# A change to a kernel

A Trainium2 kernel in Tile. Each change is traced through the code before it is run; then its result is given, and at the end why.

## The inputs

From the reference program:

~~~python
D_MODEL = 1024
BATCH = 1
SEQ = 512
DEPTH = 1
CHUNK = 64
SSD_EXPAND = 2
SSD_INNER = SSD_EXPAND * D_MODEL
SSD_HEADDIM = 64
SSD_HEADS = SSD_INNER // SSD_HEADDIM
SSD_GROUPS = 4
SSD_STATE = 128
SSD_CONV = 4
SSD_XBC = SSD_INNER + 2 * SSD_GROUPS * SSD_STATE
SSD_CHUNK = CHUNK
ATT_HEADS = 16
ATT_HEADDIM = 64
ATT_LATENT = 256
IDX_HEADS = 8
IDX_HEADDIM = 64
TOPK_MAX = 256
Q_BLOCK = 128
REL_BUCKETS = 32
REL_MAX_DIST = 128
D_FF = 2816
FFN_CONV = 3
DN_ALPHA = (2.0 * DEPTH) ** 0.25
DN_BETA = (8.0 * DEPTH) ** -0.25
LN_EPS = 1e-5
kernel_name = "hybrid_ssd_dsa_gated_deepnorm_block"
~~~

The reference program's inputs, by name, type and shape:

~~~text
x: float32 [1, 512, 1024]
ln_in_g: float32 [1024]
ln_in_b: float32 [1024]
w_in: float32 [1, 1024, 9064]
ssd_conv_w: float32 [1, 4, 3072]
ssd_conv_b: float32 [1, 3072]
ssd_dt_bias: float32 [1, 32]
ssd_A_log: float32 [1, 32]
ssd_D: float32 [1, 32]
ssd_norm_g: float32 [1, 2048]
att_kv_norm_g: float32 [1, 256]
att_w_uk: float32 [1, 16, 256, 64]
att_w_uv: float32 [1, 16, 256, 64]
idx_k_norm_g: float32 [1, 64]
idx_k_norm_b: float32 [1, 64]
rel_bias: float32 [32, 16]
w_br_ssd: float32 [1, 2048, 1024]
w_br_att: float32 [1, 1024, 1024]
w_out: float32 [1, 1024, 1024]
ln1_g: float32 [1, 1024]
ln1_b: float32 [1, 1024]
ffn_w_up: float32 [1, 1024, 5632]
ffn_conv_w: float32 [1, 3, 5632]
ffn_conv_b: float32 [1, 5632]
ffn_w_down: float32 [1, 2816, 1024]
ln2_g: float32 [1, 1024]
ln2_b: float32 [1, 1024]
~~~

## The kernel

This version passes the check below. Parts that the changes do not touch are left out, as marked.

~~~python
import itertools
import math
import numpy as np
import concourse.bass as bass
from concourse import mybir
from concourse._compat import with_exitstack
F32 = mybir.dt.float32
F32R = mybir.dt.float32r
AF = mybir.ActivationFunctionType
OP = mybir.AluOpType
PSUM = bass.MemoryType.PSUM
DRAM = bass.MemoryType.DRAM
P = 128
T = 512
NT = T // P
D = 1024
KD = D // P
NG = 4
NH = 32
FF = 2816
KF = FF // P
AH = 16
NP = AH // 2
EPS = 1e-5
ALPHA = 2.0 ** 0.25
BIG = 1e30
TOPK = 128
UW = 384
ATT_GATES = 2
SSD_GATES = 2
UNITS_A = [n / 18 for n in (0, 1, 1, 4, 2)]
UNITS_B = [n / 18 for n in (1, 2, 2, 5)]
PAD = 72
NOSYNC = mybir.DependencyInfo(mybir.DependencyClass.NoSync, mybir.DependencyReason.DATA)
VECS = [("ln_in_g", KD), ("ln_in_b", KD), ("kv_g", 2), ("conv_w", 96), ("conv_b", 24), ("norm_g", 16),
        ("ln1_g", KD), ("ln1_b", KD), ("ffn_w", 132), ("ffn_b", 44)]
ROWS = [("dt_bias", NH), ("A_log", NH), ("idx_g", 64), ("idx_b", 64), ("D", NH)]
def _offsets(parts):
    o, out = 0, {}
    for name, n in parts:
        out[name] = slice(o, o + n)
        o += n
    return out, o
def bcast(ap, n, parts=P):
    return bass.AP(tensor=ap.tensor, offset=ap.offset, ap=[[0, parts], [1, n]])
def tok(i):
    return slice(i * P, (i + 1) * P)
def half_of2(h):
    return slice(h * D, (h + 1) * D)
def half_of(h):
    return slice(h * T, (h + 1) * T)
@with_exitstack
def block_kernel(ctx, tc, A, out):
    nc = tc.nc
    E = ctx.enter_context
    cst = E(tc.tile_pool(name="cst", bufs=1))
    sml = E(tc.tile_pool(name="sml", bufs=2))
    wrw = E(tc.tile_pool(name="wrw", bufs=4))
    whl = E(tc.tile_pool(name="whl", bufs=3))
    dram = E(tc.tile_pool(name="dram", bufs=1, space=DRAM))
    ps_ = E(tc.tile_pool(name="ps", bufs=1, space=PSUM))
    pad = E(tc.tile_pool(name="pad", bufs=1, side="right"))
    pad.tile([P, PAD], F32, name="pad")
    wk = E(tc.tile_pool(name="wk", bufs=1, side="right"))
    BUFS = {"k4": 2, "g4": 2, "xs": 8, "v": 6, "y8": 2, "m2": 11, "xd": 4, "cv": 3, "e2": 2, "tn": 4, "to": 2, "kl": 2}
    def wt(tag, shape, name, dtype=F32):
        return wk.tile(shape, dtype, name=name, tag=tag, bufs=BUFS[tag])
    spread = ["m2", "m2", "xd", "m2", "cv", "m2", "m2", "xd", "m2", "cv", "m2", "xd", "m2", "cv", "m2", "xd"]
    spr = [0]
    def w16(name):
        spr[0] += 1
        return wt(spread[spr[0] % 16], [P, T], name, F32R)
    def ct(shape, name, dtype=F32):
        return cst.tile(shape, dtype, name=name, tag=name)
    def st(shape, name):
        return sml.tile(shape, F32, name=name, tag=name)
    def ps(tag, bufs=1):
        return ps_.tile([P, T], F32, name="p" + tag, tag=tag, bufs=bufs)
    def acc_tile():
        return ps("acc", 3)
    def tr_tile():
        return ps("tr", 2)
    rot = [0]
    def any_tile(tags):
        rot[0] += 1
        return ps(tags[rot[0] % len(tags)])
    def v3(t, n=NT, m=P):
        return t[:, :n * m].rearrange("p (a b) -> p a b", a=n)
    def flat(t):
        return t.rearrange("p a b -> p (a b)")
    xt = []
    for i in range(NT):
        t = wt("k4" if i < 2 else "g4", [P, D], "x")
        nc.sync.dma_start(t, A["x"][tok(i)])
        xt.append(t)
    raws = [wrw.tile([P, D], F32, name="wraw", tag="wraw") for _ in range(4)]
# ... lines 97 to 124 left out
    def rsqrt_small(src, scale, eps, n, i=0):
        v = st([P, n], f"rs_v{n}_{i}")
        nc.vector.tensor_scalar(v, src, scale, eps, OP.mult, OP.add)
        y = st([P, n], f"rs_y{n}_{i}")
        last_pow[0] = nc.gpsimd.tensor_tensor(y, v, mhalf[:, :n], OP.pow)
        return y
    def split(hi, lo, src):
        nc.scalar.activation(hi, src, AF.Copy)
        return nc.vector.tensor_tensor(lo, src, hi.bitcast(F32), OP.subtract)
    def wload(src, ahead=400, dst=None):
        cols = src.shape[1]
        with tc.high_priority(offset=ahead):
            raw = wrw.tile([P, D], F32, name="wraw", tag="wraw")
            last_w[0] = nc.sync.dma_start(raw[:, :cols], src)
            if dst is None:
                hi = whl.tile([P, D], F32R, name="whi", tag="whi")
                lo = whl.tile([P, D], F32R, name="wlo", tag="wlo")
            else:
                hi, lo = dst
            nc.scalar.activation(hi[:, :cols], raw[:, :cols], AF.Copy)
# ... lines 145 to 147 left out
    def w_halves(name, s):
        with tc.high_priority(offset=400):
            raw = wrw.tile([P, D], F32, name="wraw", tag="wraw")
            last_w[0] = nc.sync.dma_start(raw, A[name][s])
            w = [[w16("wh") for _ in range(2)] for _ in range(2)]
            for h in range(2):
                split(w[0][h], w[1][h], raw[:, half_of(h)])
        return w
    def w_(name, s, **kw):
        return wload(A[name][s], **kw)
    last_pe, chain = [None], [False]
    def pe(ins):
        if chain[0] and last_pe[0] is not None:
            tc.add_manual_dep(ins, last_pe[0].name, NOSYNC, reason="order")
        last_pe[0] = ins
    def mm(p, a, b, start, stop):
        pe(nc.tensor.matmul(p, a, b, start=start, stop=stop).ins)
    def mm_t(p, a, b):
        pe(nc.tensor.transpose(p, a, b).ins)
    def mm3(p, w, ws, r, first, last):
        mm(p, w[0][:, ws], r[0], start=first, stop=False)
        mm(p, w[1][:, ws], r[0], start=False, stop=False)
        mm(p, w[0][:, ws], r[1], start=False, stop=last)
    def proj(p, w, rhs, off=0, m=P, part=None):
        n = len(rhs)
        for k in range(*(part or (0, n))):
            mm3(p, w, slice(off + k * m, off + (k + 1) * m), rhs[k], k == 0, k == n - 1)
    def proj_h(w, p=None):
        p = p or acc_tile()
        proj(p, w, hT)
        return p
    def tok_mm(p, x, w, i, h, first, last):
        for j, (a, b) in enumerate(((0, 0), (1, 0), (0, 1))):
            nc.tensor.matmul(p, x[a][:, tok(i)], w[b][h], start=first and j == 0, stop=last and j == 2)
    def halves(w):
        return [[t[:, half_of(h)] for h in range(2)] for t in w]
    def ln_stats(src, i=0):
        s = st([P, 2, 6], "ln_st")
        for j in range(2):
            nc.vector.bn_stats(s[:, j], src[:, half_of(j)])
        mv = st([P, 2], f"ln_mv{i % 4}")
        nc.vector.bn_aggr(mv, s)
        return mv, rsqrt_small(mv[:, 1:2], 1.0, EPS, 1, i)
    def rms_root(sqs, n):
        s4 = ps("b")
        for i in range(NT):
            for j, sq in enumerate(sqs):
                mm(s4[:, i:i + 1], sq[:, tok(i)], ones[:, 0:1], start=j == 0, stop=j == len(sqs) - 1)
        return rsqrt_small(s4[:, :NT], 1.0 / n, EPS, NT)
    def rms_bcast(r):
        rb = ps("c")
        for i in range(NT):
            mm_t(rb[:, tok(i)], r[:, i:i + 1].to_broadcast([P, P]), ident)
        return rb
    def steps(p, w, rhs, off=0):
        for k in range(len(rhs)):
            proj(p, w, rhs, off=off, part=(k, k + 1))
            if k < len(rhs) - 1:
                yield
    def stack_parts(even, odd, p, scale, cols):
        for dst, b in ((even, 0), (odd, 64)):
            src = p[b:b + 64, cols]
            nc.scalar.activation(dst[b:b + 64], src, AF.Copy, scale=scale)
            nc.vector.scalar_tensor_tensor(dst[64 - b:P - b], src, scale, dst[b:b + 64].bitcast(F32),
                                           OP.mult, OP.subtract)
    htok_d = dram.tile([P, NT, D], F32, name="htok_d")
    ac_d = dram.tile([NH, T], F32, name="ac_d")
    ea_d = dram.tile([NH, T], F32, name="ea_d")
    rb_d = dram.tile([AH, UW], F32, name="rb_d")
    rs_d = dram.tile([AH, P, UW], F32, name="rs_d")
    ga_d = dram.tile([KD, P, T], F32, name="ga_d")
    ms_c = tc.tile_pool(name="mssd", bufs=1)
    mssd = ms_c.__enter__().tile([P, KD, T], F32, name="mssd")
    kp_c = tc.tile_pool(name="keep", bufs=1)
    kp = kp_c.__enter__()
    hhi = kp.tile([P, KD, T], F32R, name="hhi")
    hlo = kp.tile([P, KD, T], F32R, name="hlo")
    hT = [(hhi[:, k], hlo[:, k]) for k in range(KD)]
    maskt = [kp.tile([P, P * (i + 1)], F32, name=f"mask{i}", tag=f"mask{i}") for i in range(NT)]
    ckhi = kp.tile([P, 2, T], F32R, name="ckhi")
    cklo = kp.tile([P, 2, T], F32R, name="cklo")
    ckn = [(ckhi[:, k], cklo[:, k]) for k in range(2)]
    SH = [P, NT, NH]
    dt, dts, acT, cd = [kp.tile(SH, F32, name=n, tag=n) for n in ("dt", "dts", "acT", "cd")]
    m8 = kp.tile([P, 8], F32, name="m8")
    nc.scalar.activation(st([P, 1], "warm"), ones[:, :1], AF.Copy)
    line = {}
    def put(eng, i):
        if eng in line:
            tc.add_manual_dep(i.ins, line[eng].name, NOSYNC, reason="order")
        line[eng] = i.ins
        return i
    V, S, G = "vector", "scalar", "gpsimd"
    rss, mvs, nms = [], [], []
    for i, t in enumerate(xt):
        s = st([P, 2, 6], f"x_st{i}")
        for j in range(2):
# ... lines 245 to 248 left out
        if i < 3:
            put(G, nc.gpsimd.tensor_scalar(v, mv[:, 1:2], 1.0, EPS, OP.mult, OP.add))
        else:
            put(V, nc.vector.tensor_scalar(v, mv[:, 1:2], 1.0, EPS, OP.mult, OP.add))
        last_pow[0] = put(G, nc.gpsimd.tensor_tensor(y, v, mhalf[:, :1], OP.pow))
# ... lines 254 to 256 left out
    whls = [[whl.tile([P, D], F32R, name=n, tag=n) for n in ("whi", "wlo")] for _ in range(2)]
    y8s = [flat(wt("y8", [P, 4, T], "wq", F32R)) for _ in range(2)]
    wq = [whls[0]] + [[y[:, half_of2(j)] for y in y8s] for j in range(2)] + [whls[1]]
    def small(t, ks=slice(0, KD)):
        return t.rearrange("p (k m) -> p k m", m=P)[:, ks, :104]
    def w_hi(j, ks=slice(0, KD)):
        a, b = (small(t, ks) if j == 0 else t for t in (wq[j][0], raws[j]))
        put(S, nc.scalar.activation(a, b, AF.Copy))
    def w_lo(j):
        a, b, c = (small(t) if j == 0 else t for t in (wq[j][1], raws[j], wq[j][0]))
        put(V, nc.vector.tensor_tensor(a, b, c.bitcast(F32), OP.subtract))
    chain[0] = True
    trs = [acc_tile() for _ in range(3)] + [tr_tile() for _ in range(2)] + [ps(t) for t in "abc"]
    def warm(n):
        for _ in range(n):
            mm(trs[7][:, 3 * P:], ones, ones, start=True, stop=True)
    warm(20)
    for i, t in enumerate(xt):
        if i < 3:
            put(S, nc.scalar.activation(t, t, AF.Identity, bias=nms[i], scale=rss[i]))
        else:
            for j in range(2):
                x_ = t[:, half_of(j)]
# ... lines 280 to 286 left out
    def evict(k):
        hfs[k] = wt("v", [P, T], "hf")
        g_, b_ = vec["ln_in_g"][:, k:k + 1], vec["ln_in_b"][:, k:k + 1]
        if k in (1, 3, 5):
            put(S, nc.scalar.activation(hfs[k], trs[k], AF.Identity, bias=b_, scale=g_))
        else:
            put(V, nc.vector.tensor_scalar(hfs[k], trs[k], g_, b_, OP.mult, OP.add))
    def h_hi(k):
        put(S, nc.scalar.activation(hhi[:, k], hfs[k], AF.Copy))
    def h_lo(k):
        put(V, nc.vector.tensor_tensor(hlo[:, k], hfs[k], hhi[:, k].bitcast(F32), OP.subtract))
# ... lines 298 to 308 left out
    h_lo(2)
    evict(3)
    h_hi(3)
    evict(6)
    h_lo(3)
    w_hi(0, slice(4, KD))
    w_lo(0)
    h_hi(4)
    h_lo(4)
    w_hi(2)
    evict(5)
    evict(7)
    for k in (5, 6, 7):
        h_hi(k)
        h_lo(k)
    w_hi(3)
    for j in range(1, 4):
        w_lo(j)
    accs = [acc_tile() for _ in range(3)]
    hTq = [(a[:, P:], b[:, P:]) for a, b in hT]
    TQ = T - P
    first = [(accs[0][:104], wq[0], 104, hT), (accs[1][:, :TQ], wq[1], P, hTq), (accs[2][:, :TQ], wq[2], P, hTq)]
    def his(j, *ks):
        p, w, m, r = first[j]
        for k in ks:
            for x_ in r[k]:
                mm(p, w[0][:, k * P:k * P + m], x_, start=k == 0 and x_ is r[k][0], stop=False)
    def los(j, *ks):
        p, w, m, r = first[j]
        for k in ks:
            mm(p, w[1][:, k * P:k * P + m], r[k][0], start=False, stop=k == KD - 1)
    his(0, 0, 1)
    his(1, 0, 1)
    for k in (2, 3):
        his(0, k)
        his(1, k)
    los(0, 0, 1, 2, 3)
    his(0, 4)
    his(1, 4)
    his(2, 0, 1, 2)
    his(0, 5)
    his(1, 5)
    his(2, 3, 4, 5)
    for k in (6, 7):
        for j in range(3):
            his(j, k)
    los(0, 4, 5, 6, 7)
    los(1, *range(KD))
    los(2, *range(KD))
    chain[0] = False
    for b in range(2):
        hs = slice(b * 64, (b + 1) * 64)
        nc.vector.tensor_copy(Dv[hs], row["D"][hs].rearrange("p (q b) -> p b q", b=2)[:, b])
    smallT = wt("m2", [104, T], "smallT")
    nc.scalar.activation(smallT, accs[0][:104], AF.Copy)
    qis = [wt("y8", [P, 4, T - P], "qi", F32R) for _ in range(2)]
    qi = [qis[h // 4][:, h % 4] for h in range(8)]
    for j in range(2):
        stack_parts(qi[2 * j], qi[2 * j + 1], accs[1 + j], 1.0, slice(0, TQ))
    for j in range(2, 4):
        p = any_tile("abc")
        proj(p[:, :TQ], wq[3] if j == 2 else w_("w_qi", j), hTq)
        stack_parts(qi[2 * j], qi[2 * j + 1], p, 1.0, slice(0, TQ))
    smt = wt("xs", [P, NT, 104], "smt")
    tr = v3(tr_tile(), NT, 104)
    for i in range(NT):
        nc.tensor.transpose(tr[:, i], smallT[:, tok(i)], ident[:104, :104])
    nc.vector.tensor_copy(smt, tr)
    sp1 = wt("m2", [P, T], "sp1")
    wi = sp1[:, 160:192].rearrange("p (a b) -> p a b", a=NT)
    nc.vector.tensor_scalar(wi, smt[:, :, 96:104], 8.0 ** -0.5 * 64.0 ** -0.5, None, OP.mult)
    ikey = [None, None]
    def index_keys():
        mv4 = sp1[:, 192:200].rearrange("p (a b) -> p a b", a=NT)
        for i in range(NT):
            s = st([P, 6], "kst")
            nc.vector.bn_stats(s, smt[:, i, :64])
            nc.vector.bn_aggr(mv4[:, i], s)
        rs4 = rsqrt_small(mv4[:, :, 1], 1.0, EPS, NT)
        kn = wt("xs", [P, NT, 2, 64], "kn")
        for i in range(NT):
            nc.vector.tensor_scalar(kn[:, i, 0], smt[:, i, :64], mv4[:, i, 0:1], rs4[:, i:i + 1],
                                    OP.subtract, OP.mult)
        K4 = [P, NT, 64]
        nc.vector.tensor_tensor(kn[:, :, 0], kn[:, :, 0], row["idx_g"][:, None, :].to_broadcast(K4), OP.mult)
        nc.vector.tensor_tensor(kn[:, :, 1], kn[:, :, 0], row["idx_b"][:, None, :].to_broadcast(K4), OP.add)
        nc.vector.tensor_copy(kn[:, :, 0], kn[:, :, 1])
        khi, klo = [wt("xs", [P, T], n, F32R) for n in ("khi", "klo")]
        ikey[:] = khi, klo
        tr = tr_tile()
        for i in range(NT):
            nc.tensor.transpose(tr[:, tok(i)], kn[:, i].rearrange("p a b -> p (a b)"), ident)
        split(khi, klo, tr)
    def scores():
        khi, klo = ikey
        nc.vector.memset(maskt[0], 0.0)
        nc.vector.memset(maskt[0][:64, 64:], BIG)
        for i in range(1, NT):
            K = P * (i + 1)
            S = maskt[i]
            for h in range(8):
                p = tr_tile()
                mm(p[:, :K], qi[h][:, tok(i - 1)], khi[:, :K], start=True, stop=False)
                mm(p[:, :K], qi[h][:, tok(i - 1)], klo[:, :K], start=False, stop=True)
                r = wt("v", [P, T], "rel")
                nc.scalar.activation(r[:, :K], p[:, :K], AF.Relu)
                if h == 0:
                    nc.vector.tensor_scalar(S, r[:, :K], wi[:, i, 0:1], None, OP.mult)
                else:
                    nc.vector.scalar_tensor_tensor(S, r[:, :K], wi[:, i, h:h + 1], S, OP.mult, OP.add)
                if h == 7:
                    nc.vector.memset(S[:64, K - 64:], -3.0e38)
                yield
    def decays():
        dt4 = wt("m2", [P, 4, NT, NH], "dt4")
        u, e, s, s2 = [dt4[:, c] for c in range(4)]
        a = sp1[:, :NT * NH].rearrange("p (a b) -> p a b", a=NT)
        nc.vector.tensor_tensor(u, smt[:, :, 64:96], row["dt_bias"][:, None, :].to_broadcast(SH), OP.add)
        nc.vector.scalar_tensor_tensor(e, u, -1.0, u, OP.mult, OP.max)
        nc.scalar.activation(e, e, AF.Exp, scale=-1.0)
        nc.vector.tensor_scalar(s, e, 2.0, None, OP.add)
        nc.vector.reciprocal(s, s)
        nc.vector.tensor_tensor(s, s, e, OP.mult)
        nc.vector.tensor_tensor(s2, s, s, OP.mult)
        nc.vector.tensor_scalar(e, s2, 1.0 / 15.0, None, OP.mult)
        for c in (13, 11, 9, 7, 5, 3):
            nc.vector.scalar_tensor_tensor(e, e, 1.0 / c, s2, OP.add, OP.mult)
        nc.vector.scalar_tensor_tensor(e, e, 1.0, s, OP.add, OP.mult)
        nc.vector.tensor_scalar(u, u, 0.0, None, OP.max)
        nc.vector.scalar_tensor_tensor(dt, e, 2.0, u, OP.mult, OP.add)
        eA = sp1[:, 128:160]
        with tc.issue_after(last_pow[0].ins):
            nc.gpsimd.tensor_tensor(eA, e_t, row["A_log"], OP.pow)
        nc.vector.scalar_tensor_tensor(a, dt, -1.0, eA[:, None, :].to_broadcast(SH), OP.mult, OP.mult)
        ar = wt("m2", [NH, T], "ar")
        p = ps("c")
        for c in range(NT):
            nc.tensor.matmul(p[:NH, tok(c)], a[:, c], upper, start=True, stop=True)
        nc.scalar.activation(ar, p[:NH], AF.Copy)
        nc.sync.dma_start(ac_d, ar)
        ear = wt("m2", [NH, T], "ear")
        nc.scalar.activation(ear, ar, AF.Exp)
        nc.sync.dma_start(ea_d, ear)
        p = ps("c")
        for c in range(NT):
            nc.tensor.transpose(p[:, c * NH:(c + 1) * NH], ar[:, tok(c)], ident[:NH, :NH])
        nc.vector.tensor_copy(flat(acT), p[:, :NT * NH])
        p = ps("c")
        nc.tensor.matmul(p[:, :NT * NH], lastrow, flat(acT), start=True, stop=True)
        nc.scalar.activation(flat(cd), p[:, :NT * NH], AF.Exp)
        nc.vector.tensor_tensor(flat(u), p[:, :NT * NH], flat(acT), OP.subtract)
        nc.scalar.activation(u, u, AF.Exp)
        nc.vector.tensor_tensor(dts, dt, u, OP.mult)
    def latents():
        ck = [wt("xs", [P, T], "ck") for _ in range(2)]
        cks = [wt("m2", [P, T], "cks") for _ in range(2)]
        for j in range(2):
            p = proj_h(w_("w_ckv", j))
            nc.scalar.activation(ck[j], p, AF.Copy)
            nc.scalar.activation(cks[j], p, AF.Square)
        rb = rms_bcast(rms_root(cks, 256))
        for j in range(2):
            nc.vector.scalar_tensor_tensor(ck[j], ck[j], vec["kv_g"][:, j:j + 1], rb, OP.mult, OP.mult)
            split(ckhi[:, j], cklo[:, j], ck[j])
    def select(i, after):
        S = maskt[i]
        for r in range(TOPK // 8):
            if r == 0:
                with tc.issue_after(after.ins):
                    nc.vector.max(out=m8, in_=S)
            else:
                nc.vector.max(out=m8, in_=S)
            nc.vector.match_replace(out=S, in_to_replace=m8, in_values=S, imm_value=-3.4e38)
        nc.vector.tensor_scalar(S, S, -3.2e38, BIG, OP.is_ge, OP.mult)
    cwb = ct([P, 120], "cwb")
    nc.vector.tensor_scalar(cwb, pvec[:, voff["conv_w"].start:voff["conv_b"].stop], 0.5, None, OP.mult)
    ngh = ct([P, 16], "ngh")
    nc.vector.tensor_scalar(ngh, vec["norm_g"], 0.5, None, OP.mult)
    def conv_silu(dst, p, c):
        y = wt("cv", [P, T], "cv")
        nc.scalar.activation(y, p, AF.Identity, bias=cwb[:, 96 + c:97 + c], scale=cwb[:, 72 + c:73 + c])
        for k in (2, 1, 0):
            d = 3 - k
            nc.vector.scalar_tensor_tensor(y[:, d:], p[:, :T - d], cwb[:, 24 * k + c:24 * k + c + 1],
                                           y[:, d:], OP.mult, OP.add)
        nc.scalar.activation(dst, y, AF.Tanh)
        nc.vector.scalar_tensor_tensor(dst, dst, 1.0, y, OP.add, OP.mult)
    def in_b(g):
        bc = wt("k4", [P, 2, T], "bc")
        sins[g] = {"BT": bc[:, 0], "CT": bc[:, 1], "xs": [], "core": [], "v": []}
        p = acc_tile()
        yield from steps(p, w_("w_xbc", 16 + g), hT)
        conv_silu(bc[:, 0], p, 16 + g)
        yield
    def in_c(g):
        p = acc_tile()
        yield from steps(p, w_("w_xbc", 20 + g), hT)
        conv_silu(sins[g]["CT"], p, 20 + g)
        yield
    def in_x(g, j):
        p = acc_tile()
        yield from steps(p, w_("w_xbc", 4 * g + j), hT)
        xj = wt("xs", [P, T], "xs")
        conv_silu(xj, p, 4 * g + j)
        sins[g]["xs"].append(xj)
        yield
    def in_z(g, j):
        p = acc_tile()
        yield from steps(p, w_("w_z", 4 * g + j), hT)
        zs = wt("m2", [P, T], "zs")
        nc.scalar.activation(zs, p, AF.Tanh, scale=0.5)
        nc.vector.scalar_tensor_tensor(zs, zs, 1.0, p, OP.add, OP.mult)
        sins[g]["z", j] = zs
        ssd_gate(g, j)
        yield
    def out_br(g, s):
        w = w_("w_br_ssd", 4 * g + s)
        for j in range(2):
            n = 2 * s + j
            p = acc_tile()
            yield from steps(p, w, sins[g]["y"], off=T * j)
            if g == 0:
                nc.scalar.activation(mssd[:, n], p, AF.Copy)
            else:
                nc.vector.tensor_tensor(mssd[:, n], mssd[:, n], p, OP.add)
            yield
    def out_ga(n):
        p = acc_tile()
        yield from steps(p, w_("w_ga", n), hT)
        sg = wt("m2", [P, T], "sga")
        nc.scalar.activation(sg, p, AF.Tanh, scale=0.5)
        nc.sync.dma_start(ga_d[n], sg)
        yield
    def ssd_b(g):
        tr = v3(tr_tile())
        for c in range(NT):
            mm_t(tr[:, c], sins[g]["BT"][:, tok(c)], ident)
        bt = sins[g]["bt"] = wt("m2", [P, NT, P], "bt")
        nc.scalar.activation(bt, tr, AF.Copy)
    def ssd_cb(g):
        s_ = sins[g]
        tr = v3(tr_tile())
        for c in range(NT):
            mm(tr[:, c], s_["BT"][:, tok(c)], s_["CT"][:, tok(c)], start=True, stop=True)
        cbm = s_["cbm"] = wt("m2", [P, NT, P], "cbm")
        nc.vector.tensor_tensor(cbm, tr, upper[:, None, :].to_broadcast([P, NT, P]), OP.mult)
    def ssd_x(g, j):
        s_ = sins[g]
        x_ = s_["xs"][j]
        h0 = 2 * (4 * g + j)
        G = wt("g4", [P, 2, NT, P], "G")
        nc.sync.dma_start(G.rearrange("p a c l -> p a (c l)"),
                          bass.AP(tensor=ac_d.tensor, offset=ac_d.offset + h0 * T,
                                  ap=[[0, P], [T, 2], [1, T]]))
        eaB = wt("e2", [P, T], "eaB")
        for b in range(2):
            nc.sync.dma_start(eaB[b * 64:(b + 1) * 64], bcast(ea_d[h0 + b:h0 + b + 1, :], T, 64))
        tr = v3(tr_tile())
        for c in range(NT):
            mm_t(tr[:, c], x_[:, tok(c)], ident)
        X4, X3 = [P, NT, 2, 64], [P, NT - 1, 2, 64]
        xd = wt("xd", X4, "xd")
        xdd = wt("xd", X3, "xdd")
        tr4 = tr.rearrange("p c (h d) -> p c h d", h=2)
        hs2 = slice(h0, h0 + 2)
        nc.vector.tensor_tensor(xdd, tr4[:, :NT - 1], dts[:, :NT - 1, hs2, None].to_broadcast(X3), OP.mult)
        nc.vector.tensor_tensor(xd, tr4, dt[:, :, hs2, None].to_broadcast(X4), OP.mult)
        s_["core", j] = [xd, xdd, G, eaB, None]
    def ssd_g(g, j, n):
        G = sins[g]["core", j][2]
        h, c0 = n // 2, n % 2 * 2
        q = 2 * (4 * g + j) + h
        for c in range(c0, c0 + 2):
            nc.scalar.activation(G[:, h, c], G[:, h, c], AF.Relu, bias=acT[:, c, q:q + 1], scale=-1.0)
        if n == 3:
            nc.scalar.activation(G, G, AF.Exp, scale=-1.0)
    def ssd_gm(g, j):
        G = sins[g]["core", j][2]
        nc.vector.tensor_tensor(G, G, sins[g]["cbm"][:, None].to_broadcast([P, 2, NT, P]), OP.mult)
    def ssd_s(g, j, bank):
        s_ = sins[g]
        xd, xdd, G, eaB, _ = s_["core", j]
        h0 = 2 * (4 * g + j)
        sp = v3(ps(bank), NT - 1)
        for c in range(NT - 1):
            mm(sp[:, c], s_["bt"][:, c], xdd[:, c].rearrange("p h d -> p (h d)"), start=True, stop=True)
        pv = wt("m2", [P, NT - 1, P], "pv")
        nc.scalar.activation(pv[:, 0], sp[:, 0], AF.Copy)
        for c in range(1, NT - 1):
            for h in range(2):
                hs = slice(h * 64, (h + 1) * 64)
                nc.vector.scalar_tensor_tensor(pv[:, c, hs], pv[:, c - 1, hs],
                                               cd[:, c, h0 + h:h0 + h + 1], sp[:, c, hs],
                                               OP.mult, OP.add)
        s_["core", j][4] = pv
    def ssd_y(g, j):
        s_ = sins[g]
        xd, xdd, G, eaB, pv = s_["core", j]
        yo = ps("b")
        for c in range(1, NT):
            mm(yo[:, tok(c)], pv[:, c - 1], s_["CT"][:, tok(c)], start=True, stop=True)
        nc.vector.tensor_tensor(eaB[:, P:], yo[:, P:], eaB[:, P:], OP.mult)
    def ssd_d(g, js):
        s_ = sins[g]
        yds = [ps(t) for t in "ca"]
        for j, yd in zip(js, yds):
            xd, xdd, G, eaB, pv = s_["core", j]
            for c in range(NT):
                for h in range(2):
                    mm(yd[h * 64:(h + 1) * 64, tok(c)], xd[:, c, h], G[:, h, c], start=True, stop=True)
        for j, yd in zip(js, yds):
            q = 4 * g + j
            eaB = s_["core", j][3]
            v = wt("v", [P, T], "v")
            last_v[0] = nc.vector.scalar_tensor_tensor(v, s_["xs"][j], Dv[:, q:q + 1], yd, OP.mult, OP.add)
            nc.gpsimd.tensor_tensor(v[:, P:], v[:, P:], eaB[:, P:], OP.add)
            s_["v"].append(v)
            ssd_gate(g, j)
    def ssd_gate(g, j):
        s_ = sins[g]
        if len(s_["v"]) <= j or ("z", j) not in s_:
            return
        v = s_["v"][j]
        nc.gpsimd.tensor_tensor(v, v, s_["z", j], OP.mult)
        if "ssum" not in s_:
            s_["ssum"] = wt("m2", [P, T], "ssum")
            nc.scalar.activation(s_["ssum"], v, AF.Square)
        else:
            sq = wt("m2", [P, T], "sq")
            nc.scalar.activation(sq, v, AF.Square)
            nc.gpsimd.tensor_tensor(s_["ssum"], s_["ssum"], sq, OP.add)
    AT = (2, 6, 13, 18, 28, 32, 40)
    def ssd_root(g):
        sins[g]["r"] = rms_root([sins[g]["ssum"]], 4 * T)
    def ssd_norm(g):
        vs = sins[g]["v"]
        rb = rms_bcast(sins[g]["r"])
        yhi = wt("y8", [P, 4, T], "yhi", F32R)
        ylo = wt("y8", [P, 4, T], "ylo", F32R)
        for j in range(4):
            q = 4 * g + j
            nc.vector.scalar_tensor_tensor(vs[j], vs[j], ngh[:, q:q + 1], rb, OP.mult, OP.mult)
            split(yhi[:, j], ylo[:, j], vs[j])
        sins[g]["y"] = [(yhi[:, j], ylo[:, j]) for j in range(4)]
    def gate(sg, w):
        nc.scalar.activation(sg, proj_h(w), AF.Tanh, scale=0.5)
    def gate_att(n):
        sg = wt("m2", [P, T], "sga")
        gate(sg, w_("w_ga", n))
        nc.sync.dma_start(ga_d[n], sg)
    t5 = []
    def t5_load():
        ohb = wt("m2", [32, T], "ohb")
        nc.sync.dma_start(ohb[:, :UW], A["t5_onehot"])
        nc.sync.dma_start(ohb[:, UW:UW + AH], A["rel_bias"])
        t5.append(ohb)
    def t5_rows():
        oh, rbias = t5[0][:, :UW], t5[0][:, UW:UW + AH]
        rf = wt("m2", [AH, T], "rf")
        rrow, rfar = rf[:, :UW], rf[:, UW:UW + 1]
        p = tr_tile()
        mm(p[:AH, :UW], rbias, oh, start=True, stop=True)
        nc.vector.tensor_copy(rfar, p[:AH, 0:1])
        nc.vector.tensor_scalar(rrow, p[:AH, :UW], rfar, -1.0, OP.subtract, OP.mult)
        nc.sync.dma_start(rb_d, rrow)
        nc.sync.dma_start(rs_d, bass.AP(tensor=rb_d.tensor, offset=rb_d.offset, ap=[[UW, AH], [0, P], [1, UW]]))
    decays()
    latents()
    index_keys()
    sins, last_v, pins, ga = {}, [None], [], SSD_GATES
    score = scores()
    def run(projs, items):
        k = 0
        for p in projs:
            for _ in p:
                for f, *args in items.get(k, ()):
                    f(*args)
                k += 1
        assert k > max(items), (k, items)
    def pair(g, j, at, more=(), root=10, norm=20):
        items = {}
        more = [*more]
        if g and not j:
            more += [(root, ssd_root, g - 1), (norm, ssd_norm, g - 1)]
        x0, x1, s0, s1, y0, y1, d = at
        for n in range(4):
            more += [(x0 + 3 + 2 * n, ssd_g, g, j, n), (x1 + 4 + 2 * n, ssd_g, g, j + 1, n)]
        more += [(x0, ssd_x, g, j), (x1, ssd_x, g, j + 1), (s0, ssd_s, g, j, "a"), (s1, ssd_s, g, j + 1, "b"),
                 (s1 + 2, ssd_gm, g, j), (s1 + 5, ssd_gm, g, j + 1),
                 (y0, ssd_y, g, j), (y1, ssd_y, g, j + 1), (d, ssd_d, g, (j, j + 1))]
        for k, *f in more:
            items.setdefault(k, []).append(f)
        return items
    def scored(*ks):
        return [(k, next, score, None) for k in ks]
    def pin():
        pins.append(last_v[0])
    chain[0], last_pe[0] = True, None
    first_items = {k: [f] for k, *f in scored(*range(33, 48, 2))}
    first_items[26] = [(ssd_b, 0)]
    first_items[44] = [(ssd_cb, 0)]
    run([in_b(0), in_c(0), out_ga(0), in_x(0, 0), out_ga(1), in_x(0, 1)], first_items)
    run([in_x(0, 2), in_z(0, 0), in_x(0, 3), in_z(0, 1), in_b(1)],
        pair(0, 0, (2, 10, 14, 19, 26, 29, 36), scored(*range(1, 40, 3))))
    run([in_x(1, 0), in_x(1, 1), in_z(0, 2), in_c(1), in_z(0, 3), in_x(1, 2)],
        pair(0, 2, AT, [*scored(3, 5, 7), (21, ssd_b, 1)]))
    for g in (1, 2):
        run([in_x(g, 3), in_z(g, 0), in_b(g + 1), in_z(g, 1), out_br(g - 1, 0), out_br(g - 1, 1), in_c(g + 1)],
            pair(g, 0, AT, [(1, ssd_cb, 1), (18, t5_load), (46, t5_rows)] if g == 1 else ()))
        run([in_x(g + 1, 0), in_z(g, 2), out_br(g - 1, 2), in_x(g + 1, 1), in_z(g, 3), out_br(g - 1, 3),
             in_x(g + 1, 2)], pair(g, 2, AT, [(11, ssd_b, g + 1), (21, ssd_cb, g + 1), (42, pin)]))
    run([in_x(3, 3), in_z(3, 0), in_z(3, 1), out_br(2, 0), out_br(2, 1)],
        pair(3, 0, (0, 4, 11, 16, 25, 28, 36), [(37, pin)], norm=18))
    run([in_z(3, 2), in_z(3, 3), out_br(2, 2), out_br(2, 3)],
        pair(3, 2, (0, 3, 9, 14, 23, 25, 30)))
    chain[0] = False
    V = {}
    def values():
        for n in range(2):
            w = w_("w_uv", n, ahead=900)
            for i in range(NT):
                p = acc_tile()
                for k in range(2):
                    ws = half_of(k)
                    for j, (x_, y_) in enumerate(((ckhi, 0), (cklo, 0), (ckhi, 1))):
                        mm(p, x_[:, k, tok(i)], w[y_][:, ws], start=k == 0 and j == 0, stop=k == 1 and j == 2)
                V[i, n] = wt("xs", [P, T], "V")
                nc.scalar.activation(V[i, n], p, AF.Copy)
                yield
    yT = [None] * KD
    wk_ = [None]
    def pair_in(r, res):
        if r % 4 == 0:
            wk_[0] = w_("w_uk", r // 4)
        w = w_("w_q", r)
        p = acc_tile()
        yield from steps(p, wk_[0], ckn, off=256 * (r % 4))
        Kh = wt("k4", [P, 2, T], "Kh", F32R)
        Kl = [wt(t, [P, T], "Kl", F32R) for t in ("e2", "kl")]
        for hh, b in ((0, 0), (1, 64)):
            hs, os_ = slice(b, b + 64), slice(64 - b, P - b)
            nc.scalar.activation(Kh[hs, hh], p[hs], AF.Copy)
            nc.gpsimd.memset(Kl[hh][os_].bitcast(F32), 0.0)
            nc.vector.tensor_tensor(Kl[hh][hs], p[hs], Kh[hs, hh].bitcast(F32), OP.subtract)
            nc.vector.tensor_copy(Kh[os_, hh], Kh[hs, hh].bitcast(F32))
        yield
        p = acc_tile()
        yield from steps(p, w, hT)
        Q = wt("g4", [P, 2, T], "Q", F32R)
        stack_parts(Q[:, 0], Q[:, 1], p, -0.125, slice(0, T))
        res[:] = Q, Kh, Kl
        yield
    def gate_steps(n, att):
        w = w_("w_ga" if att else "w_gs", n)
        p = acc_tile()
        yield from steps(p, w, hT)
        sg = wt("m2", [P, T], "sgs")
        nc.scalar.activation(sg, p, AF.Tanh, scale=0.5)
        if att:
            nc.sync.dma_start(ga_d[n], sg)
        else:
            nc.vector.scalar_tensor_tensor(mssd[:, n], sg, 1.0, mssd[:, n], OP.add, OP.mult)
        yield
    class Head:
        def __init__(self, h, Q, Kh, Kl):
            self.qk = Q, Kh, Kl
            self.hh = h % 2
            self.toe = wt("to", [P, 2 * P], "toe")
            nc.sync.dma_start(self.toe, bass.AP(tensor=rs_d.tensor, offset=rs_d.offset + h * P * UW + P - 1,
                                                ap=[[UW - 1, P], [1, 2 * P]]))
            self.mn, self.mf, self.sm = [st([P, NT], n) for n in ("mn", "mf", "sm")]
            l01 = wt("v", [P, T], "l")
            self.L = [l01[:, :P], l01[:, P:3 * P]]
        def exp(self, i):
            Q, Kh, Kl = self.qk
            hh = self.hh
            K = P * (i + 1)
            f = max(K - 2 * P, 0)
            tm = wt("tn", [P, 2 * P], "tm")
            nc.gpsimd.tensor_tensor(tm[:, :K - f], maskt[i][:, f:], self.toe[:, 2 * P - K + f:], OP.add)
            p = tr_tile()
            mm(p[:, :K], Q[:, hh, tok(i)], Kh[:, hh, :K], start=True, stop=False)
            mm(p[:, :K], Q[:, hh, tok(i)], Kl[hh][:, :K], start=False, stop=True)
            if i > 1:
                self.L.append(wt("v", [P, T], "l"))
            l = self.L[i]
            ic = slice(i, i + 1)
            if f:
                nc.vector.tensor_tensor_reduce(l[:, :f], p[:, :f], maskt[i][:, :f], scale=1.0, scalar=3.0e38,
                                               op0=OP.add, op1=OP.min, accum_out=self.mf[:, ic])
            nc.vector.tensor_tensor_reduce(l[:, f:K], p[:, f:K], tm[:, :K - f], scale=1.0,
                                           scalar=self.mf[:, ic] if f else 3.0e38,
                                           op0=OP.add, op1=OP.min, accum_out=self.mn[:, ic])
            nc.scalar.activation(l[:, :K], l[:, :K], AF.Exp, bias=self.mn[:, ic], scale=-1.0,
                                 accum_out=self.sm[:, ic])
        def transpose(self, i):
            if i == 0:
                self.pt = wt("y8", [P, 3, T], "pt")
                self.rc = st([P, NT], "rc")
                nc.vector.reciprocal(self.rc, self.sm)
            K = P * (i + 1)
            l = self.L[i]
            nc.vector.tensor_scalar(l[:, :K], l[:, :K], self.rc[:, i:i + 1], None, OP.mult)
            tr = v3(any_tile("ab"))
            for j in range(i + 1):
                mm_t(tr[:, j], l[:, tok(j)], ident)
            m = min(i + 1, 3)
            nc.vector.tensor_copy(self.pt[:, :m, tok(i)], tr[:, :m])
            if i == 3:
                nc.scalar.activation(self.pt[:, 1, :P], tr[:, 3], AF.Copy)
    def pair_out(r, PT):
        o = ps("c")
        n, hb = divmod(2 * r, 8)
        for j in range(NT):
            for hh in (1, 0):
                hs = slice(hh * 64, (hh + 1) * 64)
                rhs = PT[hh][:, j, j * P:] if j < 3 else PT[hh][:, 1, :P]
                with tc.high_priority(offset=400):
                    mm(o[hs, j * P:], V[j, n][:, (hb + hh) * 64:(hb + hh + 1) * 64], rhs,
                       start=j == 0, stop=j == NT - 1)
        yT[r] = (w16("yahi"), w16("yalo"))
        split(*yT[r], o)
    def drain(it):
        for _ in it:
            pass
# ... lines 834 to 841 left out
    for s in range(4):
        drain(out_br(NG - 1, s))
    vals = values()
    chain[0] = True
    heads, work, units, plan, done = [], iter(()), 0, 0, 0
    def fill(share):
        nonlocal plan, done
        plan += share * units
        while done < round(plan):
            next(work, None)
            done += 1
    for h in range(AH + 1):
        r, hh = divmod(h, 2)
        if hh == 0:
            drain(work)
            qkv, nxt = nxt, []
            parts = [pair_in(r + 1, nxt)] if r < NP - 1 else []
            if r < NP:
                parts.append(gate_steps(r, False))
# ... lines 861 to 882 left out
    chain[0] = False
    h1 = [wt("k4" if i < 2 else "g4", [P, D], "h1") for i in range(NT)]
    lir = {(n, j): wt("m2" if j else "e2", [P, T], "li" + n) for j in range(2) for n in "gb"}
    with tc.issue_after(last_w[0].ins):
        for (n, j), t in lir.items():
# ... lines 888 to 890 left out
    for i in range(NT):
        for j in range(2):
            t = h1[i][:, half_of(j)]
            nc.gpsimd.tensor_tensor(t, t, lir["g", j], OP.mult)
            nc.gpsimd.tensor_tensor(t, t, lir["b", j], OP.add)
    mlos = [wt("y8", [P, 4, T], "mlo", F32R) for _ in range(2)]
    mT = []
    for n in range(KD):
        w = w_("w_br_att", n)
        sg = wt("v", [P, T], "sg")
        with tc.issue_after(last_w[0].ins):
# ... lines 902 to 912 left out
    KR, KW = 2, 5
    h1p = E(tc.tile_pool(name="h1T", bufs=1, reuse_waits="tile"))
    h1hi, h1lo = [h1p.tile([P, KD, T], F32R, name=n, tag=n) for n in ("h1hi", "h1lo")]
    h1T = [(h1hi[:, k], h1lo[:, k]) for k in range(KD)]
    wo_c = tc.tile_pool(name="wout", bufs=1, reuse_waits="tile")
    wop = wo_c.__enter__()
    accs = [tr_tile(), tr_tile()] + [acc_tile() for _ in range(3)] + [ps(t) for t in "abc"]
    for k in range(KR):
        w = halves(w_("w_out", k))
        for i in range(NT):
            for h in range(2):
                tok_mm(accs[2 * i + h], mT[k], w, i, h, k == 0, False)
    wo = {}
    for k in range(KR, KW):
        d = [wop.tile([P, D], F32R, name=f"wo{k}{j}", tag=f"wo{k}{j}") for j in range(2)]
        wo[k] = halves(w_("w_out", k, dst=d))
    for k in range(KW, KD):
        wo[k] = w_halves("w_out", k)
# ... lines 931 to 934 left out
    for i in range(NT):
# ... lines 936 to 941 left out
        for j in range(2):
            t = h1[i][:, half_of(j)]
            if j == 1 and i < NT - 1:
                nc.vector.tensor_scalar(t, t, mv[:, 0:1], rs, OP.subtract, OP.mult)
                nc.gpsimd.tensor_tensor(t, t, l1r["g", j], OP.mult)
                nc.gpsimd.tensor_tensor(t, t, l1r["b", j], OP.add)
            else:
                nc.vector.scalar_tensor_tensor(t, t, mv[:, 0:1], l1r["g", j], OP.subtract, OP.mult)
                nc.vector.scalar_tensor_tensor(t, t, rs, l1r["b", j], OP.mult, OP.add)
# ... lines 951 to 956 left out
    NL = 15
    fp = E(tc.tile_pool(name="f", bufs=1, reuse_waits="tile"))
    f8 = {}
    def f_tile(c):
        if c < NL:
            return fp.tile([P, T], F32R, name=f"f{c}", tag=f"f{c}")
# ... lines 963 to 969 left out
        if c % 4 == 0:
            f8[c // 4] = wt("y8", [P, 4, T], "fy", F32R)
        return f8[c // 4][:, c % 4]
    fw, fb = vec["ffn_w"], vec["ffn_b"]
    fT = []
    def up_out(n, pa, pb):
        uv = []
        for j, p in enumerate((pa, pb)):
            c = n + j * KF
            y = wt("v", [P, T], "u")
# ... lines 980 to 989 left out
        fT.append(f)
    w = [w_("w_up", s) for s in range(3)]
    accs = [acc_tile() for _ in range(3)]
    for ts in (slice(0, 2 * P), slice(2 * P, T)):
# ... lines 994 to 996 left out
    for s in range(3, 2 * KF + 1):
# ... lines 998 to 1000 left out
        if s < 2 * KF:
            p = acc_tile() if s % 2 else any_tile("abc")
            proj(p, w_("w_up", s), h1T)
            pend.append(p)
    KL = 4
    accs = [tr_tile(), tr_tile()] + [ps(t) for t in "abc"] + [acc_tile() for _ in range(3)]
    for k in range(KF - KL):
        w = halves(w_("w_down", k))
        for i in range(NT):
            for h in range(2):
# ... lines 1011 to 1019 left out
    def finish(i):
        mv, rs = ends[i]
        for h in range(2):
            t = h1[i][:, half_of(h)]
            if i == NT - 2 and h == 1:
# ... lines 1025 to 1029 left out
                with tc.issue_after(last_pow[0].ins):
                    nc.gpsimd.tensor_tensor(t, t, l2r["b", h], OP.add)
            else:
                nc.vector.scalar_tensor_tensor(t, t, mv[:, 0:1], l2r["g", h], OP.subtract, OP.mult)
                nc.vector.scalar_tensor_tensor(t, t, rs, l2r["b", h], OP.mult, OP.add)
# ... lines 1035 to 1045 left out
def _tiles(w):
    K, N = w.shape
    return np.ascontiguousarray(w.reshape(K // P, P, N // P, P).transpose(2, 1, 0, 3)).reshape(N // P, P, K)
def _chan(v):
    n = v.shape[-1]
    return np.ascontiguousarray(np.moveaxis(v.reshape(-1, n // P, P), 2, 0)).reshape(P, -1)
_THR = [1, 2, 3, 4, 5, 6, 7, 8, 12, 16, 23, 32, 46, 64, 91]
def _layout(inp):
# ... lines 1054 to 1057 left out
    A = {"x": i["x"][0], "w_qi": _tiles(qi), "w_ckv": _tiles(ckv), "w_xbc": _tiles(xbc), "w_z": _tiles(z),
# ... lines 1059 to 1065 left out
    uv = i["att_w_uv"][0].reshape(2, 8, 2, P, 64)
    A["w_uv"] = np.ascontiguousarray(uv.transpose(0, 3, 2, 1, 4)).reshape(2, P, D)
    A["w_br_att"] = _tiles(i["w_br_att"][0])
    A["w_out"] = i["w_out"][0].reshape(KD, P, D)
# ... lines 1070 to 1083 left out
    A["rel_bias"] = i["rel_bias"]
    rel = np.arange(UW) - 255
    n = np.abs(rel)
    b = (n[:, None] >= np.array(_THR)[None]).sum(1) + np.where(rel > 0, 16, 0)
    A["t5_onehot"] = (np.arange(32)[:, None] == b[None]).astype(np.float32)
    return A
def kernel(**inputs):
# ... lines 1091 to 1095 left out
    for name, a in _layout(inputs).items():
        a = np.ascontiguousarray(a)
        arrays[f"in_{name}_dram"] = a
        args[name] = nc.dram_tensor(f"in_{name}_dram", a.shape, mybir.dt.from_np(a.dtype),
                                    kind="ExternalInput").ap()
    out = nc.dram_tensor("out_0_dram", (T, D), F32, kind="ExternalOutput").ap()
# ... lines 1102 to 1106 left out
~~~

## The check

Each version is built for the chip and then run in the instruction-level simulator with its race detector on. The run must end, and the outputs must be finite and agree with the reference within bounds. A version can fail by a data race, a semaphore race, a deadlock, NaN or inf, wrong values, a read of memory that it has not written, or a refusal by the build. The simulator fills memory that was never written with NaN and refuses most reads of bytes that still belong to an earlier tile. Tile gives a tile its slot at its first write; tiles of one tag take their slots in the order in which the code first writes them, while other ready work may be reordered; a deadlock over slots is found when the kernel is built.

## Change 1, to the kernel above

~~~diff
--- before.py
+++ after.py
@@ -403,6 +403,7 @@
         khi, klo = ikey
         nc.vector.memset(maskt[0], 0.0)
         nc.vector.memset(maskt[0][:64, 64:], BIG)
+        rels = [wt("y8", [P, 4, T], "rel") for _ in range(2)]
         for i in range(1, NT):
             K = P * (i + 1)
             S = maskt[i]
@@ -410,7 +411,7 @@
                 p = tr_tile()
                 mm(p[:, :K], qi[h][:, tok(i - 1)], khi[:, :K], start=True, stop=False)
                 mm(p[:, :K], qi[h][:, tok(i - 1)], klo[:, :K], start=False, stop=True)
-                r = wt("v", [P, T], "rel")
+                r = rels[h // 4][:, h % 4]
                 nc.scalar.activation(r[:, :K], p[:, :K], AF.Relu)
                 if h == 0:
                     nc.vector.tensor_scalar(S, r[:, :K], wi[:, i, 0:1], None, OP.mult)
@@ -601,10 +602,10 @@
                                                cd[:, c, h0 + h:h0 + h + 1], sp[:, c, hs],
                                                OP.mult, OP.add)
         s_["core", j][4] = pv
-    def ssd_y(g, j):
+    def ssd_y(g, j, bank):
         s_ = sins[g]
         xd, xdd, G, eaB, pv = s_["core", j]
-        yo = ps("b")
+        yo = ps(bank)
         for c in range(1, NT):
             mm(yo[:, tok(c)], pv[:, c - 1], s_["CT"][:, tok(c)], start=True, stop=True)
         nc.vector.tensor_tensor(eaB[:, P:], yo[:, P:], eaB[:, P:], OP.mult)
@@ -685,7 +686,7 @@
                     f(*args)
                 k += 1
         assert k > max(items), (k, items)
-    def pair(g, j, at, more=(), root=10, norm=20):
+    def pair(g, j, at, more=(), root=11, norm=20):
         items = {}
         more = [*more]
         if g and not j:
@@ -695,7 +696,7 @@
             more += [(x0 + 3 + 2 * n, ssd_g, g, j, n), (x1 + 4 + 2 * n, ssd_g, g, j + 1, n)]
         more += [(x0, ssd_x, g, j), (x1, ssd_x, g, j + 1), (s0, ssd_s, g, j, "a"), (s1, ssd_s, g, j + 1, "b"),
                  (s1 + 2, ssd_gm, g, j), (s1 + 5, ssd_gm, g, j + 1),
-                 (y0, ssd_y, g, j), (y1, ssd_y, g, j + 1), (d, ssd_d, g, (j, j + 1))]
+                 (y0, ssd_y, g, j, "b"), (y1, ssd_y, g, j + 1, "a"), (d, ssd_d, g, (j, j + 1))]
         for k, *f in more:
             items.setdefault(k, []).append(f)
         return items
@@ -709,7 +710,7 @@
     first_items[44] = [(ssd_cb, 0)]
     run([in_b(0), in_c(0), out_ga(0), in_x(0, 0), out_ga(1), in_x(0, 1)], first_items)
     run([in_x(0, 2), in_z(0, 0), in_x(0, 3), in_z(0, 1), in_b(1)],
-        pair(0, 0, (2, 10, 14, 19, 26, 29, 36), scored(*range(1, 40, 3))))
+        pair(0, 0, (2, 12, 15, 21, 28, 31, 37), scored(*range(1, 40, 3))))
     run([in_x(1, 0), in_x(1, 1), in_z(0, 2), in_c(1), in_z(0, 3), in_x(1, 2)],
         pair(0, 2, AT, [*scored(3, 5, 7), (21, ssd_b, 1)]))
     for g in (1, 2):
@@ -717,15 +718,15 @@
             pair(g, 0, AT, [(1, ssd_cb, 1), (18, t5_load), (46, t5_rows)] if g == 1 else ()))
         run([in_x(g + 1, 0), in_z(g, 2), out_br(g - 1, 2), in_x(g + 1, 1), in_z(g, 3), out_br(g - 1, 3),
              in_x(g + 1, 2)], pair(g, 2, AT, [(11, ssd_b, g + 1), (21, ssd_cb, g + 1), (42, pin)]))
-    run([in_x(3, 3), in_z(3, 0), in_z(3, 1), out_br(2, 0), out_br(2, 1)],
-        pair(3, 0, (0, 4, 11, 16, 25, 28, 36), [(37, pin)], norm=18))
-    run([in_z(3, 2), in_z(3, 3), out_br(2, 2), out_br(2, 3)],
+    run([in_x(3, 3), in_z(3, 0), in_z(3, 1), in_z(3, 2), out_br(2, 0)],
+        pair(3, 0, (0, 4, 11, 16, 25, 28, 36), [(37, pin)]))
+    run([out_br(2, 1), in_z(3, 3), out_br(2, 2), out_br(2, 3)],
         pair(3, 2, (0, 3, 9, 14, 23, 25, 30)))
     chain[0] = False
     V = {}
     def values():
-        for n in range(2):
-            w = w_("w_uv", n, ahead=900)
+        ws_ = [w_("w_uv", n, ahead=(900, 250)[n]) for n in range(2)]
+        for n, w in enumerate(ws_):
             for i in range(NT):
                 p = acc_tile()
                 for k in range(2):
~~~

### Trace

1. The hunks in order.
   a. `scores()`: `rels = [wt("y8", [P, 4, T], "rel") for _ in range(2)]` is created once per generator. Tag `y8`, `BUFS["y8"]` = 2.
   b. `scores()`: the Relu destination becomes `rels[h // 4][:, h % 4]` instead of a fresh `v` tile (6 slots).
   c. `ssd_y` takes a `bank` argument; `yo = ps(bank)`.
   d. `pair`: default `root` goes from 10 to 11; `ssd_y` gets banks "b" and "a".
   e. The second `run` gets times (2, 12, 15, 21, 28, 31, 37).
   f. The two group-3 runs exchange `in_z(3, 2)` and `out_br(2, 1)`; the explicit `norm=18` becomes the default 20.
   g. `values()` creates both `w_uv` loads first, with `ahead` 900 and 250.

2. Hunks a and b, facts on `y8`. Same-tag tiles share `bufs` slots, so `y8` has two. Its users in code order up to this point are the two `wq` tiles (`y8s`), then `qis = [wt("y8", [P, 4, T - P], "qi", F32R) for _ in range(2)]`, then the two new `rels`. The next are `yhi` and `ylo` in `ssd_norm`. The slot is sized to the largest tile, [P, 4, 512] of 4 bytes = 8192 bytes per partition, and the `wq` tiles already have that size, so the new tiles add no space.

   The `qi` tiles are first written by `stack_parts(qi[2 * j], qi[2 * j + 1], ...)`, before `decays()`. The `wq` tiles in those slots have their last readers in `his` and `los` for j = 1 and 2. Those matmuls precede the `stack_parts` that read `accs[1]` and `accs[2]`, so `qis` can take both slots.

3. How long do the `qi` tiles live? `qi = [qis[h // 4][:, h % 4] for h in range(8)]`, so heads 0 to 3 are in `qis[0]` and heads 4 to 7 in `qis[1]`. The readers in `scores()` are `mm(p[:, :K], qi[h][:, tok(i - 1)], khi[:, :K], ...)` and the `klo` twin.
   - i = 1, h = 0: reads `qis[0]` at columns 0 to 127 and writes a `tr` bank.
   - i = 2, h = 3: reads `qis[0]` at columns 128 to 255.
   - i = 3, h = 3: reads `qis[0]` at columns 256 to 383; this is its last reader.
   - i = 3, h = 7: the last reader of `qis[1]`.

   A tile's release depends on all its accessors, so `qis[0]` is not free before the 20th `next(score)` and `qis[1]` not before the 24th.

4. When does `rels[0]` need its slot? A tile takes its slot at its first write, not at the `wt` call. That write is `nc.scalar.activation(r[:, :K], p[:, :K], AF.Relu)` at i = 1, h = 0, in the first `next(score)`. Both `y8` slots then belong to `qis[0]` and `qis[1]`. Could a third slot exist? `wt` passes `bufs=BUFS[tag]`, and the diff leaves `"y8": 2` alone, so none does.

5. Can the scheduler run all 24 score matmul pairs first, free `qis`, and only then place `rels[0]`? Each step takes `p = tr_tile()`, tag `tr`, two banks. Step 1's `p` is released only after its Relu, which is the stuck write. Step 2 can take the other bank; step 3 needs the first back, or that of step 2, whose Relu also writes `rels[0]` and is stuck too. Its first write, the `khi` matmul at i = 1, h = 2, therefore waits for the Relu of step 1 or of step 2. The last `qis[0]` read, at i = 3, h = 3, comes later still in the order of the `tr` tag.

   The PE stream also has `chain[0] = True`, which adds a NoSync edge from each matmul to the previous one, so the later `qi` matmuls cannot pass the blocked one.

   The cycle is: Relu (1, 0) → slot of `qis[0]` → matmul (3, 3) → `tr` bank → Relu (1, 0). If either `rels` tile were given the slot of `qis[1]` first, the same path runs through matmul (3, 7). No reordering of ready work breaks it. This is a deadlock over slots, found when the kernel is built.

6. Does the old code have the same shape? There, `r` was a `v` tile, released after the `scalar_tensor_tensor` that follows it and independent of `qi`. The cycle comes from the new tag alone.

7. Hunks c and d, banks. Each of "a", "b" and "c" is one slot. For times `AT`, `ssd_s` writes "a" at 13 and "b" at 18; `ssd_y` writes "b" at 28 and "a" at 32; `ssd_d` writes "c" and "a" at 40. Each earlier reader (`pv`, the `eaB` multiply) precedes the next writer in code, so the new "a" use only rotates the slot. The `eaB` multiply has one PSUM input, which is legal for VectorE. `rms_root` at 11 uses "b" and `rms_bcast` at 20 uses "c"; neither holds a tile that waits on a later one.

8. Hunk e. Each projection gives 8 trips: `steps` yields 7 times and the caller once. Five of them make 40, numbers 0 to 39. The largest item is 37, both for `d` and for the last of `range(1, 40, 3)`, so `assert k > max(items)` holds. The score steps number 8 + 13 + 3 = 24 = 3 × 8, as before. `ssd_g` ends at 2 + 9 = 11 and 12 + 10 = 22, before `ssd_gm` at 23 and 26. `ssd_s` at 15 and 21 follows `ssd_x` at 2 and 12. The order closes.

9. Hunk f. `out_br(2, 0)` is now fifth, so it starts after 32 trips and reads `sins[2]["y"]`, set by `ssd_norm` at 20. `out_br` gives 2 × 4 = 8 trips. The first run still has 40 trips against a maximum of 37, and the second 32 against 30. `in_z(3, 2)` runs early; its `ssd_gate` returns because `len(s_["v"]) <= j`, and the later `ssd_d` calls the gate again. `zs` holds an `m2` slot longer; that pressure is not decided by one line.

10. Hunk g. Two `w_uv` weights would hold two of the three `whi`/`wlo` pairs while `w_uk` holds one across four pairs. Does that block `w_q`? `wload` and the calls around the head loop are partly left out, so this stays open. It lies far after the scores in any case.

11. Weighing. The slot cycle of steps 3 to 5 is certain on every schedule: two `y8` slots, both held by `qi` until i = 3, while the first Relu at i = 1 must have one of them. The possible pressure of steps 9 and 10 comes later and is unproven. The forecast is a deadlock, reported while the kernel is being built.

Verdict before the run: it deadlocks (chance of passing: 3 in 100).

### Result

The version deadlocked.

~~~text
DeadlockException: Deadlock detected!
Tile Kl_4539 (needed by I-4545, InstMemset from kernel.py::752) is waiting for a slot of tag 'kl' of pool 'wk' (bufs=2); all of that tag's slots are held by Kl_3892, Kl_4313.
Tile G_1297 (needed by I-1298, InstDMACopy from kernel.py::561) is waiting for a slot of tag 'g4' of pool 'wk' (bufs=2); all of that tag's slots are held by G_1025, G_942.
Tile eaB_1299 (needed by I-1300, InstDMACopy from kernel.py::566) is waiting for a slot of tag 'e2' of pool 'wk' (bufs=2); all of that tag's slots are held by eaB_1027, eaB_944.
Tile whi_996 (needed by I-998, InstActivation from kernel.py::144) is waiting for a slot of tag 'whi' (without tag= or offset=, a tile's tag is its name) of pool 'whl' (bufs=3); all of that tag's slots are held by whi_799, whi_857, whi_924.
Tile rel_811 (needed by I-816, InstActivation from kernel.py::415) is waiting for a slot of tag 'y8' of pool 'wk' (bufs=2); all of that tag's slots are held by qi_382, qi_383.
Tile wraw_1282 (needed by I-1283, InstDMACopy from kernel.py::138) is waiting for a slot of tag 'wraw' (without tag= or offset=, a tile's tag is its name) of pool 'wrw' (bufs=4); all of that tag's slots are held by wraw_1067, wraw_1142, wraw_1203, wraw_994.
Tile ptr_835 (needed by I-836, InstMatmult from kernel.py::164) is waiting for a slot of tag 'tr' of pool 'ps' (bufs=2); all of that tag's slots are held by ptr_813, ptr_824.
If the tiles on a line above must be live at the same time, raise bufs= for their tag or give some of them another tag.
  line 1103, in kernel: with _tile.TileContext(nc, schedule_with_timeline_sim=True) as tc:
~~~

## Trying a fix

Steps 3 to 5 found this: `rel_811`, first written by Relu I-816, waits on `y8`, held by `qi_382` and `qi_383`; `ptr_835` waits on `tr`. The repair needs slots independent of `qi`; `kl` has two, idle until `pair_in`, and keeps `rel` off `v`.

~~~diff
--- before.py
+++ after.py
@@ -404,5 +404,4 @@
         nc.vector.memset(maskt[0], 0.0)
         nc.vector.memset(maskt[0][:64, 64:], BIG)
-        rels = [wt("y8", [P, 4, T], "rel") for _ in range(2)]
         for i in range(1, NT):
             K = P * (i + 1)
@@ -412,5 +411,5 @@
                 mm(p[:, :K], qi[h][:, tok(i - 1)], khi[:, :K], start=True, stop=False)
                 mm(p[:, :K], qi[h][:, tok(i - 1)], klo[:, :K], start=False, stop=True)
-                r = rels[h // 4][:, h % 4]
+                r = wt("kl", [P, T], "rel")
                 nc.scalar.activation(r[:, :K], p[:, :K], AF.Relu)
                 if h == 0:
~~~

Each `rel` is released after its one vector reader, which needs only `wi` and `S`, so two `kl` slots rotate and the `tr` banks follow. The size equals `Kl`, so no space is added, and all 24 writes precede the first `Kl`. The remaining risk is a hidden fault: both `w_uv` weights beside `w_uk` fill three `whi` slots, and the head loop that interleaves them is partly left out. Chance of passing: 77 in 100.

The patched version passed the check.

The run confirms that the `rel` tiles can leave `y8`, and that the rest of the change builds and gives right values beside them, both `w_uv` loads included; no hunk was tested alone, and the patched version was not run on a chip. The patch cures the fault. It gives up the place in `y8`, and with two `kl` slots, against six of `v`, a Relu waits for the reader two steps back. No other printed place needs mending.

## Why change 1 failed

The deciding rule comes from Tile's slot model: a slot stays taken until every accessor of its tile has run, so when all slots of a tag are taken, at least one of them must be able to come free without the first write of the tile that waits for it. Before the change the `v` tag protected the Relu: no `qi` tile lives there, and each `rel` tile was free again after its one vector reader.

On a chip. The build stops while the instructions are being ordered, so no program exists and nothing reaches a chip.

The trace in hindsight. The real cause was reached. Step 5 decided it, and the `tr` line of the message bears out its "step 3 needs the first back".

One detail is false. Step 6 says `r` was "released after the `scalar_tensor_tensor` that follows it"; at h = 0 the reader is `tensor_scalar`, so that holds for 21 of the 24 steps. The conclusion is unaffected.

The recounts hold: 20th and 24th steps, 8 + 13 + 3 = 24, 40 trips against 37, 32 against 30, 8192 bytes. Step 9 left `m2` pressure open and step 10, resting partly on left-out lines, left the `w_uv` weights open. The patched version keeps both edits and passes, so neither deadlocks there.

To carry over. When a scratch tile is moved to another pool tag, list the tiles already holding that tag's slots, and check that a slot can come free: the last accessors of at least one of those tiles must not depend, through data, slots of another tag or a queue chain, on the scratch tile's first write.
